# A change to a kernel

A Trainium2 kernel in raw Bass. Each change is traced through the code before it is run; then its result is given, and at the end why.

## The inputs

From the reference program:

~~~python
D_MODEL = 1024
BATCH = 1
SEQ = 512
DEPTH = 1
CHUNK = 64
Q_BLOCK = 128
N_MEM = 256
HEAD_DIM = 64
A_HEADS = 4
A_QK_DIM = HEAD_DIM
A_V_DIM = 2 * HEAD_DIM
B_HEADS = 8
B_DIM = HEAD_DIM
B_LEFT_CHUNKS = 8
B_BAND = B_LEFT_CHUNKS + 1
REL_CLIP = 128
C_HEADS = 4
C_DIM = 128
D_FF = 2816
ROPE_THETA = 10000.0
EPS = 1e-6
NEG = -1e30
N_BRANCH = 3
A_Q = A_HEADS * 2 * A_QK_DIM
A_V = A_HEADS * A_V_DIM
B_W = B_HEADS * B_DIM
C_W = C_HEADS * C_DIM
BRANCH_W = 512
IN_COLS = 2 * A_Q + A_V + 3 * B_W + C_W
_first_inputs = first_inputs
_narrow_inputs = first_inputs
MEM_LEN = 256
NSA_HEADS = 16
NSA_KV_GROUPS = 4
NSA_HPG = NSA_HEADS // NSA_KV_GROUPS
CMP_LEN = 32
CMP_STRIDE = 16
CMP_HIDDEN = 256
SEL_BLOCK = 64
SEL_TOPK = 8
WINDOW = 512
ROPE_THETA_2 = 500000.0
ROPE_DIM = HEAD_DIM // 4
RNN_WIDTH = D_MODEL
RNN_BLOCKS = 16
RNN_BLOCK_DIM = RNN_WIDTH // RNN_BLOCKS
CONV_WIDTH = 4
RGLRU_C = 8.0
XATTN_HEADS = 4
XATTN_WIDTH = XATTN_HEADS * HEAD_DIM
D_FF_2 = 4 * D_MODEL
def setup_inputs(seed=0):
    out = dict(first_inputs(seed))
    for name, value in second_inputs(seed + 1).items():
        if name != "x":
            out[name + "_2"] = value
    return out
def setup_inputs(seed=0):
    import zlib
    import numpy as np
    out = dict(_drawn_inputs(seed))
    spreads = {}
    factors = {'mem_2': 8.0,
     'g_mix_2': 8.0,
     'w_in_2': 8.0,
     'cmp_pos_k_2': 8.0,
     'cmp_pos_v_2': 64.0,
     'w_cmp_k1_2': 8.0,
     'w_cmp_k2_2': 8.0,
     'w_cmp_v1_2': 8.0,
     'w_cmp_v2_2': 8.0,
     'conv_w_2': 64.0,
     'conv_b_2': 64.0,
     'w_rg_a_2': 64.0,
     'b_rg_a_2': 64.0,
     'w_rg_i_2': 64.0,
     'b_rg_i_2': 64.0,
     'rg_lambda_2': 64.0,
     'g_mem_2': 8.0,
     'w_mem_kv_2': 8.0,
     'w_xo_2': 8.0,
     'w_o_2': 8.0,
     'g_mlp_2': 64.0,
     'g_final_2': 8.062,
     'w_up_2': 6.456,
     'w_down_2': 5.896}
    for name, (base, spread) in spreads.items():
        noise = np.random.default_rng([zlib.crc32(name.encode()), seed]).standard_normal(out[name].shape)
        drawn = base * np.exp(spread * noise) if base else spread * noise
        out[name] = __import__('jax').numpy.asarray(drawn.astype(out[name].dtype))
    for name, factor in factors.items():
        out[name] = (out[name] * factor).astype(out[name].dtype)
    return out
~~~

## The kernel

This version passes the check below. Parts that the changes do not touch are left out, as marked.

~~~python
import math
from contextlib import ExitStack
import numpy as np
import concourse.bass as bass
from concourse import mybir
F32 = mybir.dt.float32
F32R = mybir.dt.float32r
ACT = mybir.ActivationFunctionType
ALU = mybir.AluOpType
AX = mybir.AxisListType
P = 128
T = 512
TT = T // P
D = 1024
DC = D // P
MEM = 256
MT = MEM // P
# ... lines 18 to 22 left out
NCMP = 31
NC32 = 32
HD = 64
# ... lines 26 to 48 left out
def shape_constants():
# ... lines 50 to 52 left out
        at, n = CST_COLS[name]
# ... lines 54 to 77 left out
    ang = (np.arange(NCMP) * 16 + 31)[:, None].astype(f) * inv2
# ... lines 79 to 85 stand in the diff
        top = [16512]
        peak = [0]
        def place(name, shape, dt=F32, at=None):
            size = 4
            for n in shape[1:]:
                size *= n
            off = top[0] if at is None else at
            t = nc.alloc_sbuf_tensor_at(name, shape, dt, offset=off)
            if at is None:
                top[0] += (size + 31) // 32 * 32
                peak[0] = max(peak[0], top[0])
                assert top[0] <= 229344, (name, top[0])
            return t
# ... lines 99 to 112 left out
        m2v = place("m2v", [P, MT, 256])
# ... lines 114 to 118 left out
        kcT = place("kcT", [P, 2, NC32])
        vcp = place("vcp", [P, 4, HD])
        norm_at = top[0]
# ... lines 122 to 132 left out
        def C(name):
            at, n = CST_COLS[name]
            return cst[:, at:at + n]
# ... lines 136 to 138 left out
        ident = C("ident")
# ... lines 140 to 153 left out
        QZ = [place(f"QZ{s}", [P, T]) for s in range(4)]
# ... lines 155 to 159 left out
        QT = place("QT", [P, 4, T])
# ... lines 161 to 171 left out
        Z = [place(f"Z{s}", [P, 4, T]) for s in range(2)]
# ... lines 173 to 176 left out
        kct = place("kct", [NCMP, 4, HD])
        crn = place("crn", [NCMP, 4, 4, 8])
        top[0] = arena
        xc = place("xc", [P, DC, T])
        rg = place("rg", [P, DC, T])
        gi = place("gi", [P, DC, T])
        av = place("av", [P, DC, T])
        wrg = [place(f"wrg{s}", [P, DC, P]) for s in range(2)]
        xp = [place(f"xp{s}", [P, T + 4], at=norm_at + 2080 * s) for s in range(2)]
# ... lines 186 to 192 stand in the diff
        PT2_at = top[0]
# ... lines 194 to 210 left out
        ps = [ctx.enter_context(nc.psum_tensor(f"ps{b}", [P, T], F32)) for b in range(8)]
# ... lines 212 to 217 left out
        mm_free = [sem(f"mm_free{b}") for b in range(8)]
# ... lines 219 to 230 left out
        stages = {}
# ... lines 232 to 244 left out
        def quad_stage(name, its, w, c0, step=512, off=256):
            stage(name, its, [cols_of(w, c0, step), cols_of(w, c0 + off, step)], [(8, 256)] * 2, range(4), [1, 3])
        def down_stage(name, its, w, r0, nk):
            src = [lambda i, s=s: rows(w)[:, r0:r0 + nk, bass.ds(i * 256 + 128 * s, 128)] for s in range(2)]
# ... lines 249 to 253 left out
        W2 = a["w_in_2"][0]
# ... lines 255 to 263 left out
                  [(8, 256), (4, 256)], range(4), [1, 3])
# ... lines 265 to 272 stand in the diff
        tok_stage("kwv", 1, W2, 2048)
        stage("qx", 1, [cols_of(W2, 4656, 0), cols_of(W2, 2560, 0, 48)], [(8, 256), (8, 48)], (0, 1, 2), [1, 2])
        quad_stage("m0", 2, W2, 4912)
        stage("xo", 1, [cols_of(a["w_xo_2"][0], 0, 0, 512), cols_of(a["w_xo_2"][0], 512, 0, 512)], [(2, 512)] * 2, range(8), [3, 7])
# ... lines 277 to 298 left out
        G0, at = {}, 0
# ... lines 300 to 303 left out
        for n, tiles, chunks in (("mk", MT, 4), ("m2", 0, 2), ("aq", 4, 4), ("ak", 4, 4), ("bq", 4, 4),
                                 ("bk", 4, 4), ("cq", 4, 4), ("q0", 4, 4), ("q1", 4, 4), ("kk", 4, 4)):
# ... lines 306 to 308 left out
        red0, at = {}, 0
        for n, c in (("mk", MT), ("aq", 4), ("ak", 4), ("bq", 4), ("bk", 4), ("cq", 4)):
            red0[n] = at
# ... lines 312 to 318 stand in the diff
        cmp_rb, cmp_h, cmp_hid, cmp_o, cmp_copied, cmp_rope, cmp_turn = (sem(x) for x in (
            "cmp_rb", "cmp_h", "cmp_hid", "cmp_o", "cmp_copied", "cmp_rope", "cmp_turn"))
        xp_ready, xc_ready, rg_full, rg_sig, rg_u = (sem(x) for x in ("xp_ready", "xc_ready", "rg_full", "rg_sig", "rg_u"))
        m2_copied, lam_sum, lam_exp, y_done, y2_done, merged = (sem(x) for x in ("m2_copied", "lam_sum", "lam_exp", "y_done", "y2_done", "merged"))
        vc_step, xp_zero, sp_in, sp_exp, sp_ready = (sem(x) for x in ("vc_step", "xp_zero", "sp_in", "sp_exp", "sp_ready"))
        rg_a, rg_t, rg_m2, rg_mult = (sem(x) for x in ("rg_a", "rg_t", "rg_m2", "rg_mult"))
        out_ready, acc_zero, qz_zero, vc_done, wrg_zero = (sem(x) for x in ("out_ready", "acc_zero", "qz_zero", "vc_done", "wrg_zero"))
        attn_at = {}
        atc = [0, 0, 0, 0]
        for n, its, steps, turns, maps, groups in (("A", 2, 16, 8, 2, 2), ("B", 4, 8, 8, 2, 1), ("C", 2, 8, 8, 2, 2),
# ... lines 329 to 366 left out
        def pool_squares(pool, j, first=False):
# ... lines 368 to 370 left out
            with pool.Fori(0, DC // 2) as i:
                for s in range(2):
                    pool.wait_ge(sq_ready, i * 2 + (8 * j + s + 1))
                    pool.wait_ge(sq_used, i * 2 + (8 * j + s + 2))
                    pool.tensor_tensor(acc[:, :], acc[:, :], sqb[s][:, :], ALU.add).then_inc(sq_used, 1)
        @block.gpsimd
        def _(pool):
            pool.memset(ones[:, :], 1.0).then_inc(pool_cst, 1)
            pool.memset(eps[:, :], EPS).then_inc(pool_cst, 1)
            pool.memset(kcT[:, :, :], 0.0).then_inc(pool_cst, 1)
# ... lines 381 to 391 stand in the diff
                    pool.wait_ge(o_free, O_RING + attn_at["B"]["O0"])
                else:
                    pool.wait_ge(s_masked, attn_at["B"]["S0"] + 4 * (h - 1))
# ... lines 395 to 403 stand in the diff
                pool.dma_start(w1c[m][:, :, :], a[f"w_cmp_{n}1_2"][0].rearrange("(m p) n -> p m n", p=P)).then_inc(cmp_in, 16)
                pool.dma_start(w2c[:, m, :, :], a[f"w_cmp_{n}2_2"][0].rearrange("(c p) n -> p c n", p=P)).then_inc(cmp_in, 16)
            for m in range(2):
# ... lines 407 to 414 stand in the diff
            pool.wait_ge(wrg_zero, 2)
            for m, n in enumerate("ai"):
# ... lines 417 to 422 stand in the diff
                pool.wait_ge(qz_zero, 4 + z)
# ... lines 424 to 432 stand in the diff
            def __init__(self, eng, sem_):
                self.eng, self.sem, self.n, self.i, self.per = eng, sem_, 0, None, 0
            def __call__(self, ins):
                ins.then_inc(self.sem, 1)
                self.n += 1
                self.eng.wait_ge(self.sem, self.n if self.i is None else self.i * self.per + self.n)
# ... lines 439 to 455 left out
        def free_after(S, b, i):
            return i + (S["m0"][b] + 2)
# ... lines 458 to 631 left out
        def dve_attention(dve, order, name, stage_in, mask_of, gate_of=None):
# ... lines 633 to 706 left out
        def pe_cols(pe, S, banks, rh, rl, ready, n=T, width_=P):
            def body(i):
                for s in range(2):
                    nk, nc_ = S["shp"][s]
                    pe.wait_ge(w_lo[s], i + (S["k0"] + 1))
                    for g, b in enumerate(banks[s]):
                        pe.wait_ge(mm_free[b], free_before(S, b, i))
                        for kc in range(nk):
                            at = kc * nc_ + g * P
                            if g == 0:
                                ready(pe, s, kc)
                            mm = mm3(pe, ps[b][:, 0:n], whi[s][:, at:at + P], wlo[s][:, at:at + P],
                                     rh(i, s, kc), rl(i, s, kc), kc == 0, kc == nk - 1)
                        mm.then_inc(mm_full[b], 1)
            loop(pe, S["its"], body)
# ... lines 722 to 771 left out
        hh = lambda i, s, kc: hH[:, kc, :]
        hl = lambda i, s, kc: hL[:, kc, :]
        gh = lambda i, s, kc: gH[:, kc, :]
        gl = lambda i, s, kc: gL[:, kc, :]
        QUAD = [(0, 1), (2, 3)]
# ... lines 777 to 789 left out
        def pv_rows(ob, r0, val, src, start=True, stop=True):
# ... lines 791 to 814 left out
        def pe_compress(pe):
            pe.wait_ge(cmp_in, 64)
            for m in range(2):
# ... lines 818 to 825 left out
                for g in range(4):
                    for hc in range(2):
# ... lines 828 to 839 stand in the diff
# ... lines 840 to 845 left out
        def _(pe):
# ... lines 847 to 865 left out
            def mem_ready(m):
                def ready(pe_, s, kc):
                    pe_.wait_ge(mem_lo, 8 * m + kc + 1)
# ... lines 869 to 882 stand in the diff
            pe_toks(pe, stages["av"], 0, hH, hL, no_wait)
            pe_turn(pe, "ak", tk_cols, 4)
# ... lines 885 to 890 stand in the diff
            pe_toks(pe, stages["bv"], 0, hH, hL, no_wait)
# ... lines 892 to 895 left out
            pe_toks(pe, stages["cq"], 0, hH, hL, no_wait)
            pe_turn(pe, "cq", tk_cols, 4)
# ... lines 898 to 903 stand in the diff
                        pe_.wait_ge(o_lo, 4 * n + kc + 1)
                pe_cols(pe, stages[f"gate{n}"], QUAD,
# ... lines 906 to 921 stand in the diff
                    pe_turn(pe, "q0", k2_cols, 4)
            pe_toks(pe, stages["ksv"], 0, hH, hL, no_wait)
            pe_turn(pe, "q1", k2_cols, 4)
            pe_toks(pe, stages["kwv"], 0, hH, hL, no_wait)
# ... lines 926 to 941 left out
            for aa in range(2):
                def k_of(i, h, m, n, aa=aa):
                    return kcT[:, aa, :] if m == "c" else kT2[:, (2 if m == "w" else 0) + aa, 0:n]
                pe_attention(pe, f"N{aa}", lambda i, h, m, q: QZ2[h][:, q * P:(q + 1) * P], k_of, pv_n(aa))
# ... lines 946 to 951 stand in the diff
                pe.wait_ge(w_lo[s], S["k0"] + 1)
                for g in range(4):
                    b = 4 * s + g
                    pe.wait_ge(mm_free[b], free_before(S, b, 0))
                    for kc in range(2):
                        pe.wait_ge(ox_lo, kc + 1)
                        at = kc * 512 + g * P
# ... lines 959 to 964 stand in the diff
                pe_cols(pe, stages[f"mu{half}"], QUAD, hh, hl, hset_ready("g_mlp"))
                pe_cols(pe, stages[f"md{half}"], [(0,), (2,)], gh, gl, gready(f"m{half}"))
# ... lines 967 to 1017 left out
        def act_quad(act, name, evac, after=None):
            S = stages[name]
            def body(i):
                for b in range(4):
                    act.wait_ge(mm_full[b], full(S, b, i))
                    evac(i, b)
                    if b % 2 == 1:
                        act_split(act, S, b // 2, i)
                if after:
                    after(i)
            loop(act, S["its"], body)
# ... lines 1029 to 1056 left out
        def _(act):
# ... lines 1058 to 1068 left out
            for s in range(2):
                act.wait_ge(w_raw[s], 16)
                act.activation(whi[s][:, :], wraw[s][:, :], ACT.Copy).then_inc(w_hi[s], 1)
            for m in range(2):
                for c in range(DC):
                    n = 4 * m + c // 2
                    act.wait_ge(mem_turned, n + 1)
                    act.activation(mH[m][:, c, :], ps[n % 4][:, (c % 2) * MEM:(c % 2 + 1) * MEM], ACT.Copy,
# ... lines 1077 to 1082 stand in the diff
            act_split(act, stages["m2"], 0, 0)
            S = stages["m2"]
            for t in range(MT):
                act.wait_ge(mm_full[t], full(S, t, 0))
                act.activation(m2v[:, t, :], ps[t][:, 256:512], ACT.Copy).then_inc(m2_copied, 1)
                act.activation(tkM[:, t, 0:256], ps[t][:, 0:256], ACT.Copy).then_inc(mm_free[t], 1)
# ... lines 1089 to 1100 stand in the diff
                    act_turned(act, "aq", 4, lambda c: QT[:, c, :])
                act_tok_norm(act, name, TT, 8, tk)
            act_split(act, stages["av"], 0, 0)
# ... lines 1104 to 1109 stand in the diff
                    act_turned(act, "bq", 4, lambda c: QT[:, c, :], gs[:, 1:2])
# ... lines 1111 to 1115 left out
            act_split(act, stages["cq"], 0, 0)
# ... lines 1117 to 1122 stand in the diff
                for c in range(4):
                    act.activation(oH[n % 2][:, c, :], oT[:, 4 * n + c, :], ACT.Copy).then_inc(o_hi, 1)
            act.wait_ge(o_free, O_RING + attn_at["C"]["O0"] + 4)
# ... lines 1126 to 1144 left out
            def resid_evac(name, j):
                S = stages[name]
                def evac(i, b):
                    act.wait_ge(mm_free[b], free_after(S, b, i))
                    act.wait_ge(sq_used, 8 * j + 4 * i + b + 1)
# ... lines 1150 to 1155 stand in the diff
                act_down(act, f"dn2{half}", NORM["final"] if half else None)
            act_norm_scale(act, "final")
            for c in range(DC):
# ... lines 1159 to 1165 stand in the diff
                    if m and not hc:
                        act.wait_ge(cmp_o, 1)
                    act.activation(hid[:, hc, :], ps[4 + hc][:, 0:4 * NCMP], ACT.Gelu_apprx_tanh).then_inc(cmp_hid, 1)
# ... lines 1169 to 1180 stand in the diff
                    act.wait_ge(xc_ready, c - 1)
                act.activation(xp[c % 2][:, 3:T + 3], ps[b][:, :], ACT.Copy).then_inc(mm_free[b], 1)
            act.wait_ge(xp_zero, 2)
            act_quad(act, "xr", x_evac)
            act.wait_ge(sp_in, 1)
            act.activation(sp8[:, 1, :], sp8[:, 0, :], ACT.Exp, scale=-1.0).then_inc(sp_exp, 1)
# ... lines 1187 to 1190 left out
            act.wait_ge(sp_ready, 1)
            act.wait_ge(rg_sig, 16)
            for c in range(DC):
# ... lines 1194 to 1204 stand in the diff
                    if used + n >= 2:
                        act.wait_ge(merged, used + n - 1)
# ... lines 1207 to 1212 stand in the diff
                    act_turned(act, "q0", 4, lambda c: q2[:, c, :], 0.125)
                act_plain_toks(act, "q", n, lambda t: tk2[:, t, :].rearrange("p (j g d) -> p g j d", g=2, j=4),
                               src=lambda t: ps[t][:, :].rearrange("p (g j d) -> p g j d", g=2, j=4))
# ... lines 1216 to 1226 left out
            for g in range(2):
                act.wait_ge(mm_full[g], full(S, g, 0))
                act.activation(qx[:, g, :], ps[g][:, :], ACT.Copy, scale=0.125).then_inc(mm_free[g], 1)
# ... lines 1230 to 1233 left out
            act_turned(act, "kk", 4, lambda c: kT2[:, c, :])
# ... lines 1235 to 1240 stand in the diff
            act_quad(act, "m0", gate_evac(8))
            S = stages["xo"]
            for s in range(2):
                for g in range(4):
                    b = 4 * s + g
                    act.wait_ge(mm_full[b], full(S, b, 0))
                    act.activation(yx[:, b, :], ps[b][:, :], ACT.Copy).then_inc(mm_free[b], 1)
# ... lines 1248 to 1253 stand in the diff
            for half in range(2):
# ... lines 1255 to 1323 left out
        def dve_quad(dve, name, work=None):
            S = stages[name]
            def body(i):
                for b in range(4):
                    if work:
                        work(i, b)
                    if b % 2 == 1:
                        dve_split(dve, S, b // 2, i)
            loop(dve, S["its"], body)
        def dve_tok_norm(dve, order, name, tiles, heads, tkb, rope=None):
# ... lines 1334 to 1376 left out
        def _(dve):
# ... lines 1378 to 1392 left out
            for m in range(2):
                dve.wait_ge(mem_sd, m + 1)
                order(dve.reciprocal(st[:, 72 + 2 * m:74 + 2 * m], st[:, 68 + 2 * m:70 + 2 * m]))
                for t in range(MT):
                    ins = dve.tensor_scalar(memx[m][:, t, :], memx[m][:, t, :], st[:, 72 + 2 * m + t:73 + 2 * m + t], None, ALU.mult)
# ... lines 1398 to 1404 left out
            for m in range(2):
                for c in range(DC):
                    n = 4 * m + c // 2
                    dve.wait_ge(mem_hi, 2 * n + 2)
                    dve.scalar_tensor_tensor(mL[m][:, c, :], ps[n % 4][:, (c % 2) * MEM:(c % 2 + 1) * MEM],
                                             V("mem_norm" if m == 0 else "g_mem", c), f32(mH[m][:, c, :]),
# ... lines 1411 to 1420 stand in the diff
            dve.wait_ge(lam_exp, 1)
# ... lines 1422 to 1427 stand in the diff
                if scale != 1.0:
# ... lines 1429 to 1441 left out
            def stage_a(i):
                for h in range(2):
                    for m in range(2):
                        r = slice(HD * m, HD * m + HD)
                        ins = dve.tensor_copy(QZ[2 * h + m][r, :], QT[r, i * 2 + h, :])
                ins.then_inc(staged, 1)
            after_turns("ak", "av")
# ... lines 1449 to 1454 stand in the diff
            for s in range(2):
# ... lines 1456 to 1467 left out
            def stage_c(i):
                dve.wait_ge(pv_done, M_(attn_at["C"], i, 0) + PV_RING)
                for h in range(2):
                    dve.tensor_copy(QZ[h][:, :], QT[:, i * 2 + h, :])
# ... lines 1472 to 1477 stand in the diff
                    dve.tensor_tensor(oL[n % 2][:, c, :], oT[:, 4 * n + c, :], f32(oH[n % 2][:, c, :]), ALU.subtract).then_inc(o_lo, 1)
            split_o(0)
            split_o(1)
            for n in range(3):
                S = stages[f"gate{n}"]
                def body(i, S=S, n=n):
                    dve_split(dve, S, 0, i)
                    for g in range(2):
# ... lines 1486 to 1490 left out
                        if n:
                            dve.wait_ge(mm_free[2 + g], free_after(S, 2 + g, i))
                            ins = dve.tensor_tensor(yc, yc, gt[g][:, :], ALU.add)
# ... lines 1494 to 1501 left out
            def resid(name):
                S = stages[name]
                def work(i, b):
                    dve.wait_ge(mm_full[b], full(S, b, i))
                    x_ = xT[:, 4 * i + b, :]
# ... lines 1507 to 1512 stand in the diff
                dve_down(dve, f"dn2{half}", 0.5)
            dve_norm_scale(dve, order, "final")
# ... lines 1515 to 1540 stand in the diff
            L = lambda n: sp8[:, n, :]
            order(dve.tensor_scalar(L(5), V("rg_lambda", 0, 8), -1.0, None, ALU.mult))
            dve.tensor_tensor(L(0), L(5), V("rg_lambda", 0, 8), ALU.max).then_inc(sp_in, 1)
            def conv(i, b):
# ... lines 1545 to 1548 left out
                for k in range(1, 4):
                    ins = dve.scalar_tensor_tensor(xc[:, c, :], xp[c % 2][:, k:T + k], w(k), xc[:, c, :], ALU.mult, ALU.add)
# ... lines 1551 to 1568 left out
            dve.tensor_scalar(L(7), L(4), 8.0, None, ALU.mult).then_inc(sp_ready, 1)
# ... lines 1570 to 1572 left out
            for c in range(DC):
# ... lines 1574 to 1591 stand in the diff
# ... lines 1592 to 1601 left out
            for aa in range(2):
                def stage_n(i, aa=aa):
                    for h in range(4):
                        r = slice(HD * (h // 2), HD * (h // 2) + HD)
                        ins = dve.tensor_copy(QZ2[h][r, :], q2[r, 4 * aa + 2 * i + h % 2, :])
# ... lines 1607 to 1611 left out
            def stage_x(i):
                for h in range(2):
                    r = slice(HD * h, HD * h + HD)
# ... lines 1615 to 1620 stand in the diff
            def merge(S, used, src, last):
                def work(i, b):
                    c = 4 * i + b
                    dve.wait_ge(mm_free[b], free_after(S, b, i))
                    dve.tensor_tensor(src[:, c, :], src[:, c, :], sgm[c % 2][:, :], ALU.mult).then_inc(merged, 1)
                    dve.wait_ge(merged, used + c + 1)
                    ins = dve.tensor_tensor(yacc[:, c, :], yacc[:, c, :], src[:, c, :], ALU.add)
                    if last:
                        ins.then_inc(y2_done, 1)
                return work
            dve_quad(dve, "m0", merge(stages["m0"], 8, yn, False))
            for s in range(2):
                dve_split(dve, stages["xo"], s, 0)
# ... lines 1634 to 1639 stand in the diff
# ... lines 1640 to 1664 left out
_INS = ("x", "mem", "ffn1_wg", "ffn1_wu", "ffn1_wd", "w_in", "w_mem_kv", "w_gate", "w_branch", "w_out",
        "ffn2_wg", "ffn2_wu", "ffn2_wd", "mem_2", "w_in_2", "w_cmp_k1_2", "w_cmp_k2_2", "w_cmp_v1_2", "w_cmp_v2_2",
        "w_rg_a_2", "w_rg_i_2", "w_mem_kv_2", "w_xo_2", "w_o_2", "w_up_2", "w_down_2")
def lay_out(inputs):
    arrays = {n: np.ascontiguousarray(inputs[n]) for n in _INS}
    vec = np.zeros((P, NVEC), np.float32)
    def put(name, a):
        at, n = VEC_COLS[name]
# ... lines 1673 to 1676 left out
    for name, src in (("ffn1_norm", "ffn1_norm"), ("mix_norm", "mix_norm"), ("mem_norm", "mem_norm"),
                      ("ffn2_norm", "ffn2_norm"), ("final_norm", "final_norm"), ("g_mix", "g_mix_2"),
                      ("g_mem", "g_mem_2"), ("g_mlp", "g_mlp_2"), ("g_final", "g_final_2"), ("a_sub", "a_sub_norm"),
                      ("c_q", "c_q_norm"), ("c_k", "c_k_norm"), ("b_gate", "b_gate"), ("conv_w", "conv_w_2"),
                      ("conv_b", "conv_b_2"), ("b_rg_a", "b_rg_a_2"), ("b_rg_i", "b_rg_i_2"), ("rg_lambda", "rg_lambda_2"),
                      ("pos_k", "cmp_pos_k_2"), ("pos_v", "cmp_pos_v_2")):
        put(name, by_chunk(g[src]))
    for name, src in (("b_q", "b_q_norm"), ("b_k", "b_k_norm")):
# ... lines 1685 to 1687 left out
    put("a_kg", np.broadcast_to(g["a_k_norm"].reshape(1, HD), (P, HD)))
    arrays["vec"] = vec
    arrays["cst"] = shape_constants()
# ... lines 1691 to 1700 stand in the diff
    arrays = lay_out(inputs)
    nc = bacc.Bacc("TRN2", target_bir_lowering=False, num_devices=1)
    make(nc, arrays)
    r = run_bass_kernel_spmd(nc, [{f"in_{n}": v for n, v in arrays.items()}], core_ids=[0])
    return r.results[0]["out_0"]
~~~

## The check

Each version is built for the chip and then run in the instruction-level simulator with its race detector on. The run must end, and the outputs must be finite and agree with the reference within bounds. A version can fail by a data race, a semaphore race, a deadlock, NaN or inf, wrong values, a read of memory that it has not written, or a refusal by the build. The simulator fills memory that was never written with NaN and refuses most reads of bytes that still belong to an earlier tile.

## Change 1, to the kernel above

~~~diff
--- before.py
+++ after.py
@@ -79,7 +79,7 @@
     put("cosC", np.cos(ang).astype(f))
     put("sinC", np.sin(ang).astype(f))
     return out
-def build(nc, a, out):
+def build(nc, a, out, stop=None):
     ctx = ExitStack()
     with ctx:
         sem = lambda name: ctx.enter_context(nc.semaphore(name))
@@ -186,7 +186,7 @@
         rt2 = [place(f"rt2{s}", [P, T], at=norm_at + 4160 + 2048 * s) for s in range(2)]
         sp8 = place("sp8", [P, 8, 8], at=norm_at + 8256)
         gg = place("gg", [P, DC, T], at=xT_at)
-        sgm = [place(f"sgm{s}", [P, T], at=norm_at + 4160 + 2048 * s) for s in range(2)]
+        sgm = [place(f"sgm{s}", [P, T], at=norm_at + 2080 * s) for s in range(2)]
         yacc = xc
         top[0] = arena + 16384
         QZ2 = [place(f"QZn{s}", [P, T]) for s in range(4)]
@@ -265,8 +265,8 @@
         quad_stage("wo", 2, a["w_out"][0], 0)
         ffn_stages(2, a["ffn2_wg"][0], a["ffn2_wu"][0], a["ffn2_wd"][0])
         quad_stage("kc", 1, W2, 1024)
+        quad_stage("gr", 2, W2, 3632)
         quad_stage("xr", 2, W2, 2608)
-        quad_stage("gr", 2, W2, 3632)
         quad_stage("m1", 2, W2, 4912 + 1024)
         tok_stage("q", 2, W2, 0)
         tok_stage("ksv", 1, W2, 1536)
@@ -312,7 +312,8 @@
             at += c
         spill = nc.dram_tensor("residual", (P, DC * T), F32, kind="Internal").ap()
         sp_out, spilled, spill_back = sem("sp_out"), sem("spilled"), sem("spill_back")
-        bias_in, z_in, cmp_in, rg_in = sem("bias_in"), sem("z_in"), sem("cmp_in"), sem("rg_in")
+        bias_in, cmp_in, rg_in = sem("bias_in"), sem("cmp_in"), sem("rg_in")
+        z_in = [sem(f"z_in{m}") for m in range(2)]
         xt_ready, x_turned, mem_norm_ready, mem_lo, mem_turned, mem_hi, mem_sd, mem_sq = (sem(x) for x in (
             "xt_ready", "x_turned", "mem_norm_ready", "mem_lo", "mem_turned", "mem_hi", "mem_sd", "mem_sq"))
         o_hi, o_lo, ox_hi, ox_lo, out_copied, out_turned = (sem(x) for x in ("o_hi", "o_lo", "ox_hi", "ox_lo", "out_copied", "out_turned"))
@@ -381,11 +382,13 @@
             pool.memset(vcp[:, :, :], 0.0).then_inc(pool_cst, 1)
             pool.memset(diag[:, 0, 0:2], 0.0).then_inc(sq_used, 2)
             pool_squares(pool, 0)
+            if stop == "mk": return
             pool_squares(pool, 1)
             for z in range(4):
                 half = slice(64, 128) if z % 2 == 0 else slice(0, 64)
                 pool.wait_ge(sq_used, 2 + 16) if z == 0 else pool.wait_ge(qz_zero, z)
                 pool.memset(QZ[z][half, :], 0.0).then_inc(qz_zero, 1)
+            if stop in ("aq", "ak", "av", "bq"): return
             for h in range(8):
                 b = bias2[h % 2]
                 if h < 2:
@@ -395,9 +398,11 @@
                 pool.dma_start(b[:, :], a["rel"][h]).then_inc(bias_in, 16)
                 pool.wait_ge(bias_in, 16 * (h + 1))
                 pool.tensor_tensor(b[:, T - P:T], b[:, T - P:T], C("mask_chunk")[:, T - P:T], ALU.add).then_inc(bias_ready, 1)
+            if stop in ("gate0", "wo"): return
             pool_squares(pool, NORM["ffn2"])
             pool_squares(pool, NORM["final"])
             pool_squares(pool, NORM["g_mix"])
+            if stop == "kc": return
             pool.wait_ge(h_lo, 8 * (HSET["g_mix"] + 1))
             pool.dma_start(spill, xT[:, :, :].rearrange("p c t -> p (c t)")).then_inc(spilled, 16)
             for m, n in enumerate("kv"):
@@ -407,8 +412,8 @@
                 for g in range(4):
                     pool.wait_ge(mm_free[2 * m + g // 2], 1 + stages["kc"]["m0"][2 * m + g // 2] + 1)
                     src = kcv[64 * (g % 2):64 * (g % 2) + 64, 2 * m + g // 2, :]
-                    pool.dma_start(Z[m][0:64, g, :], src).then_inc(z_in, 16)
-                    pool.dma_start(Z[m][64:128, g, 0:T - 1], src[:, 1:T]).then_inc(z_in, 16)
+                    pool.dma_start(Z[m][0:64, g, :], src).then_inc(z_in[m], 16)
+                    pool.dma_start(Z[m][64:128, g, 0:T - 1], src[:, 1:T]).then_inc(z_in[m], 16)
             pool.wait_ge(vc_done, 1)
             for m in range(2):
                 pool.memset(wrg[m][:, :, :], 0.0).then_inc(wrg_zero, 1)
@@ -417,6 +422,7 @@
                 w = a[f"w_rg_{n}_2"][0].rearrange("(c b) i j -> b i c j", b=2)
                 for b in range(2):
                     pool.dma_start(wrg[m][64 * b:64 * b + 64, :, 64 * b:64 * b + 64], w[b]).then_inc(rg_in, 16)
+            if stop in ("xr", "gr", "m1", "q"): return
             pool.wait_ge(mm_free[3], 1 + stages["m1"]["m0"][3] + 2)
             for z in range(4):
                 half = slice(64, 128) if z < 2 else slice(0, 64)
@@ -424,9 +430,11 @@
                 pool.memset(QZ2[z][half, :], 0.0).then_inc(qz_zero, 1)
             pool.wait_ge(qz_zero, 8)
             pool.memset(PTc[:, :], 0.0).then_inc(qz_zero, 1)
+            if stop in ("m0", "xo", "m2g"): return
             pool.wait_ge(pv_done, PV_RING + attn_at["X"]["M0"])
             pool.wait_ge(spilled, 16)
             pool.dma_start(xT[:, :, :].rearrange("p c t -> p (c t)"), spill).then_inc(spill_back, 16)
+            if stop == "wo2": return
             pool_squares(pool, NORM["g_mlp"])
             pool_squares(pool, NORM["g_final"])
         class Order:
@@ -828,12 +836,11 @@
                         mm = pe.matmul(ps[6 + m][0:NCMP, g * HD:(g + 1) * HD], hid[:, hc, g * NCMP:(g + 1) * NCMP],
                                        w2c[:, m, hc, :], start=hc == 0, stop=hc == 1)
                 mm.then_inc(cmp_o, 1)
-                if m == 0:
-                    pe.wait_ge(cmp_rope, 1)
-                    for aa in range(2):
-                        mm = pe.transpose(ps[6][:, 256 + aa * NC32:256 + aa * NC32 + NCMP],
-                                          kct[:, 2 * aa:2 * aa + 2, :].rearrange("p g d -> p (g d)"), ident[0:NCMP, 0:NCMP])
-                    mm.then_inc(cmp_turn, 1)
+            pe.wait_ge(cmp_rope, 1)
+            for aa in range(2):
+                mm = pe.transpose(ps[6][:, 256 + aa * NC32:256 + aa * NC32 + NCMP],
+                                  kct[:, 2 * aa:2 * aa + 2, :].rearrange("p g d -> p (g d)"), ident[0:NCMP, 0:NCMP])
+            mm.then_inc(cmp_turn, 1)
         def pe_rg(pe):
             pe.wait_ge(rg_in, 64)
             for c in range(DC):
@@ -869,14 +876,17 @@
                 return ready
             pe.wait_ge(mem_lo, 16)
             pe_toks(pe, stages["mk"], 0, mH[0], mL[0], mem_ready(0), MT)
+            if stop == "mk0": return
             pe_toks(pe, stages["mv"], 0, mH[0], mL[0], no_wait, MT)
             pe_turn(pe, "mk", mem_cols, 4, MT)
             pe_toks(pe, stages["m2"], 0, mH[1], mL[1], no_wait, MT)
             pe_turn(pe, "m2", mem_cols, 2, MT)
             pe.wait_ge(turn_free, 6)
             pe_norm(pe, "ffn1")
+            if stop == "up10": return
             pe_ffn(pe, 1, "ffn1")
             pe_norm(pe, "mix")
+            if stop == "aq": return
             pe_toks(pe, stages["aq"], 0, hH, hL, hset_ready("mix"))
             pe_toks(pe, stages["ak"], 0, hH, hL, no_wait)
             pe_turn(pe, "aq", tk_cols, 4)
@@ -885,6 +895,7 @@
             pe_attention(pe, "A", lambda i, h, m, q: QZ[2 * h + m][:, q * P:(q + 1) * P],
                          lambda i, h, m, n: KT[:, i * 2 + h, 0:n], pv_a)
             attention_over(pe, "A")
+            if stop == "bq": return
             pe_toks(pe, stages["bq"], 0, hH, hL, no_wait)
             pe_toks(pe, stages["bk"], 0, hH, hL, no_wait)
             pe_turn(pe, "bq", tk_cols, 4)
@@ -898,6 +909,7 @@
             pe_attention(pe, "C", lambda i, h, m, q: QZ[h][:, q * P:(q + 1) * P],
                          lambda i, h, m, n: mkT[:, i * 2 + h, :], pv_c)
             attention_over(pe, "C")
+            if stop == "gate0": return
             for n in range(3):
                 def ready(pe_, s, kc, n=n):
                     if s == 1:
@@ -906,16 +918,20 @@
                         lambda i, s, kc, n=n: hH[:, kc, :] if s == 0 else oH[n % 2][:, kc, :],
                         lambda i, s, kc, n=n: hL[:, kc, :] if s == 0 else oL[n % 2][:, kc, :], ready)
             pe_cols(pe, stages["wo"], QUAD, hh, hl, hset_ready("y1"))
+            if stop == "up20": return
             pe_norm(pe, "ffn2")
             pe_ffn(pe, 2, "ffn2")
             pe_norm(pe, "final")
             pe_norm(pe, "g_mix")
+            if stop == "kc": return
             pe_cols(pe, stages["kc"], QUAD, hh, hl, hset_ready("g_mix"))
+            pe_cols(pe, stages["gr"], QUAD, hh, hl, no_wait)
             pe_compress(pe)
+            if stop == "xr": return
             pe_cols(pe, stages["xr"], QUAD, hh, hl, no_wait)
             pe_rg(pe)
-            pe_cols(pe, stages["gr"], QUAD, hh, hl, no_wait)
             pe_cols(pe, stages["m1"], QUAD, hh, hl, no_wait)
+            if stop == "q": return
             for n in range(2):
                 pe_toks(pe, stages["q"], n, hH, hL, no_wait)
                 if n:
@@ -946,6 +962,7 @@
             pe_attention(pe, "X", lambda i, h, m, q: QZ2[2 * h][:, q * P:(q + 1) * P],
                          lambda i, h, m, n: m2kT[:, i, :], pv_x)
             attention_over(pe, "X")
+            if stop == "m0": return
             pe_cols(pe, stages["m0"], QUAD, hh, hl, no_wait)
             S = stages["xo"]
             for s in range(2):
@@ -959,6 +976,7 @@
                         mm = mm3(pe, ps[b][:, :], whi[s][:, at:at + P], wlo[s][:, at:at + P], oxH[:, kc, :], oxL[:, kc, :], kc == 0, kc == 1)
                     mm.then_inc(mm_full[b], 1)
             pe_cols(pe, stages["m2g"], QUAD, hh, hl, no_wait)
+            if stop == "wo2": return
             pe_cols(pe, stages["wo2"], QUAD, hh, hl, hset_ready("y2"))
             pe_norm(pe, "g_mlp")
             for half in range(2):
@@ -1077,6 +1095,7 @@
                                    scale=V("mem_norm" if m == 0 else "g_mem", c)).then_inc(mem_hi, 1)
             act_split(act, stages["mk"], 0, 0)
             act_tok_norm(act, "mk", MT, 4, tkM)
+            if stop == "mk0": return
             act_split(act, stages["mv"], 0, 0)
             act_plain_toks(act, "mv", 0, lambda t: mv[:, t, :], MT)
             act_turned(act, "mk", 4, lambda c: mkT[:, c, :], V("c_k"), MEM)
@@ -1089,12 +1108,14 @@
             act_split(act, S, 1, 0)
             act_turned(act, "m2", 2, lambda c: m2kT[:, c, :], 1.0, MEM)
             act_norm(act, "ffn1")
+            if stop == "up10": return
             for half in range(2):
                 act_ffn_up(act, 1, half)
                 act_down(act, f"dn1{half}", NORM["mix"] if half else None)
             act.wait_ge(lam_sum, 1)
             act.activation(lamw[:, 2:4], lamw[:, 0:2], ACT.Exp).then_inc(lam_exp, 1)
             act_norm(act, "mix")
+            if stop == "aq": return
             for n, name in enumerate(("aq", "ak")):
                 act_split(act, stages[name], 0, 0)
                 if n:
@@ -1104,6 +1125,7 @@
             act_plain_toks(act, "av", 0, lambda t: Vt[:, t, :])
             act_turned(act, "ak", 4, lambda c: KT[:, c, :])
             act_attention(act, "A", None)
+            if stop == "bq": return
             for n, name in enumerate(("bq", "bk")):
                 act_split(act, stages[name], 0, 0)
                 if n:
@@ -1117,6 +1139,7 @@
             act_tok_norm(act, "cq", TT, 4, tk)
             act_turned(act, "cq", 4, lambda c: QT[:, c, :], gs[:, 2:3])
             act_attention(act, "C", lambda i, g: oT[:, i * 2 + (8 + g), :])
+            if stop == "gate0": return
             def split_o(n):
                 if n == 2:
                     act.wait_ge(mm_full[3], full(stages["gate0"], 3, 3))
@@ -1150,6 +1173,7 @@
                     act.activation(sqb[b % 2][:, :], xT[:, 4 * i + b, :], ACT.Square).then_inc(sq_ready, 1)
                 return evac
             act_quad(act, "wo", resid_evac("wo", NORM["ffn2"]))
+            if stop == "up20": return
             act_norm(act, "ffn2")
             for half in range(2):
                 act_ffn_up(act, 2, half)
@@ -1159,7 +1183,10 @@
                 act.wait_ge(h_tmp, 8 * NORM["final"] + c + 1)
                 act_sq(act, NORM["g_mix"], c)
             act_norm(act, "g_mix")
+            if stop == "kc": return
             act_quad(act, "kc", lambda i, b: act.activation(kcv[:, b, :], ps[b][:, :], ACT.Copy).then_inc(mm_free[b], 1))
+            act.wait_ge(spilled, 16)
+            act_quad(act, "gr", lambda i, b: act.activation(gg[:, 4 * i + b, :], ps[b][:, :], ACT.Gelu_apprx_tanh).then_inc(mm_free[b], 1))
             for m in range(2):
                 for hc in range(2):
                     act.wait_ge(cmp_h, 2 * m + hc + 1)
@@ -1169,12 +1196,11 @@
                 act.wait_ge(cmp_o, m + 1)
                 dst = kct[:, :, :] if m == 0 else vcp[0:NCMP, :, :]
                 act.activation(dst, ps[6 + m][0:NCMP, 0:256].rearrange("p (g d) -> p g d", g=4), ACT.Copy).then_inc(cmp_copied, 1)
-                if m == 0:
-                    act.wait_ge(cmp_turn, 1)
-                    act.activation(kcT[:, :, 0:NCMP], ps[6][:, 256:256 + 2 * NC32].rearrange("p (a n) -> p a n", a=2)[:, :, 0:NCMP],
-                                   ACT.Copy).then_inc(vc_step, 1)
+            act.wait_ge(cmp_turn, 1)
+            act.activation(kcT[:, :, 0:NCMP], ps[6][:, 256:256 + 2 * NC32].rearrange("p (a n) -> p a n", a=2)[:, :, 0:NCMP], ACT.Copy)
             act.wait_ge(cmp_copied, 2)
             act.activation(lamw[:, 6:7], lamw[:, 4:5], ACT.Copy).then_inc(vc_done, 1)
+            if stop == "xr": return
             def x_evac(i, b):
                 c = 4 * i + b
                 if c >= 2:
@@ -1194,11 +1220,6 @@
                 act.activation(av[:, c, :], rg[:, c, :], ACT.Exp, scale=sp8[:, 6, c:c + 1]).then_inc(rg_a, 1)
                 act.wait_ge(rg_a, c + 1)
                 act.activation(rg[:, c, :], rg[:, c, :], ACT.Tanh, scale=sp8[:, 7, c:c + 1]).then_inc(rg_t, 1)
-            act.wait_ge(spilled, 16)
-            act_quad(act, "gr", lambda i, b: act.activation(gg[:, 4 * i + b, :], ps[b][:, :], ACT.Gelu_apprx_tanh).then_inc(mm_free[b], 1))
-            for c in range(DC):
-                act.wait_ge(rg_m2, c + 1)
-                act.activation(rg[:, c, :], rg[:, c, :], ACT.Sqrt).then_inc(rg_mult, 1)
             def gate_evac(used):
                 def evac(i, b):
                     n = 4 * i + b
@@ -1207,6 +1228,10 @@
                     act.activation(sgm[n % 2][:, :], ps[b][:, :], ACT.Sigmoid).then_inc(mm_free[b], 1)
                 return evac
             act_quad(act, "m1", gate_evac(0))
+            for c in range(DC):
+                act.wait_ge(rg_m2, c + 1)
+                act.activation(rg[:, c, :], rg[:, c, :], ACT.Sqrt).then_inc(rg_mult, 1)
+            if stop == "q": return
             for n in range(2):
                 act_split(act, stages["q"], 0, n)
                 if n:
@@ -1235,6 +1260,7 @@
             for aa in range(2):
                 act_attention(act, f"N{aa}", lambda i, g, aa=aa: yn[:, 4 * aa + 2 * g + i, :])
             act_attention(act, "X", lambda i, g: ox[:, i, :])
+            if stop == "m0": return
             act.wait_ge(o_free, O_RING + attn_at["X"]["O0"] + 2)
             for c in range(2):
                 act.activation(oxH[:, c, :], ox[:, c, :], ACT.Copy).then_inc(ox_hi, 1)
@@ -1248,6 +1274,7 @@
                 act_split(act, S, s, 0)
             act_quad(act, "m2g", gate_evac(16))
             act_hset(act, "y2", lambda c: act.wait_ge(y2_done, c + 1), lambda c: yacc[:, c, :])
+            if stop == "wo2": return
             act.wait_ge(spill_back, 16)
             act_quad(act, "wo2", resid_evac("wo2", NORM["g_mlp"]))
             act_norm(act, "g_mlp")
@@ -1411,10 +1438,12 @@
                                              ALU.mult, ALU.subtract).then_inc(mem_lo, 1)
             dve_split(dve, stages["mk"], 0, 0)
             dve_tok_norm(dve, order, "mk", MT, 4, tkM)
+            if stop == "mk0": return
             for n in ("mv", "m2"):
                 for s in range(2):
                     dve_split(dve, stages[n], s, 0)
             dve_norm(dve, order, "ffn1")
+            if stop == "up10": return
             for half in range(2):
                 dve_ffn_up(dve, 1, half)
                 dve_down(dve, f"dn1{half}", 0.5)
@@ -1422,6 +1451,7 @@
             order(dve.tensor_tensor(lamw[:, 4:5], lamw[:, 3:4], lamw[:, 2:3], ALU.subtract))
             dve.tensor_scalar(gs[:, 3:4], lamw[:, 4:5], -LAMBDA_INIT, None, ALU.add)
             dve_norm(dve, order, "mix")
+            if stop == "aq": return
             cos_, sin_ = (C(n).rearrange("p (q d) -> p q d", q=TT) for n in ("cosA", "sinA"))
             for r, (n, scale) in enumerate((("a_qg", HD ** -0.5), ("a_kg", 1.0))):
                 g_ = lambda a_, b_: V(n, a_, b_).unsqueeze(1).broadcast_to([P, TT, b_])
@@ -1449,6 +1479,7 @@
             dve.wait_ge(qz_zero, 4)
             mask1 = lambda t, n: C("mask_chunk")[:, T - n:T]
             dve_attention(dve, order, "A", stage_a, mask1)
+            if stop == "bq": return
             for name in ("bq", "bk"):
                 dve_split(dve, stages[name], 0, 0)
                 dve_tok_norm(dve, order, name, TT, 8, tk)
@@ -1472,6 +1503,7 @@
                     ins = dve.tensor_copy(vst[:, 2 * h:2 * h + 2, :], mv[:, :, bass.ds((i * 2 + h) * P, P)])
                 ins.then_inc(staged, 1)
             dve_attention(dve, order, "C", stage_c, lambda t, n: C("mask_chunk")[:, 0:n])
+            if stop == "gate0": return
             def split_o(n):
                 for c in range(4):
                     dve.wait_ge(o_hi, 4 * n + c + 1)
@@ -1507,6 +1539,7 @@
                     dve.tensor_tensor(x_, ps[b][:, :], x_, ALU.add).then_inc(mm_free[b], 1)
                 return work
             dve_quad(dve, "wo", resid("wo"))
+            if stop == "up20": return
             dve_norm(dve, order, "ffn2")
             for half in range(2):
                 dve_ffn_up(dve, 2, half)
@@ -1515,26 +1548,29 @@
             for c in range(DC):
                 dve.scalar_tensor_tensor(xT[:, c, :], xT[:, c, :], V("final_norm", c), ps[5][:, :], ALU.mult, ALU.mult).then_inc(h_tmp, 1)
             dve_norm(dve, order, "g_mix")
+            if stop == "kc": return
             for s in range(2):
                 dve_split(dve, stages["kc"], s, 0)
-            dve.wait_ge(z_in, 16 * 16)
-            for m in range(2):
+            def blocks(m):
+                dve.wait_ge(z_in[m], 16 * 8)
                 for k in range(16):
                     if m and not k:
                         dve.wait_ge(cmp_h, 2)
                     dve.tensor_scalar(RB[:, k, :, :], Z[m][:, :, 2 * k:2 * k + 16 * (NCMP - 1) + 1:16],
                                       V("pos_k" if m == 0 else "pos_v", k), None, ALU.add).then_inc(cmp_rb, 1)
-                if m == 0:
-                    dve.wait_ge(cmp_copied, 1)
-                    x1, x2 = kct[:, :, 0:8], kct[:, :, 8:16]
-                    c_ = C("cosC")[0:NCMP, :].unsqueeze(1).broadcast_to([NCMP, 4, 8])
-                    s_ = C("sinC")[0:NCMP, :].unsqueeze(1).broadcast_to([NCMP, 4, 8])
-                    r_ = [crn[:, n, :, :] for n in range(4)]
-                    for n, (x_, f_) in enumerate(((x1, c_), (x2, s_), (x2, c_), (x1, s_))):
-                        ins = dve.tensor_tensor(r_[n], x_, f_, ALU.mult)
-                    order(ins)
-                    dve.tensor_tensor(x1, r_[0], r_[1], ALU.subtract)
-                    dve.tensor_tensor(x2, r_[2], r_[3], ALU.add).then_inc(cmp_rope, 1)
+            dve_quad(dve, "gr", lambda i, b: blocks(0) if (i, b) == (1, 0) else None)
+            blocks(1)
+            dve.wait_ge(cmp_copied, 1)
+            x1, x2 = kct[:, :, 0:8], kct[:, :, 8:16]
+            c_ = C("cosC")[0:NCMP, :].unsqueeze(1).broadcast_to([NCMP, 4, 8])
+            s_ = C("sinC")[0:NCMP, :].unsqueeze(1).broadcast_to([NCMP, 4, 8])
+            r_ = [crn[:, n, :, :] for n in range(4)]
+            for n, (x_, f_) in enumerate(((x1, c_), (x2, s_), (x2, c_), (x1, s_))):
+                ins = dve.tensor_tensor(r_[n], x_, f_, ALU.mult)
+            order(ins)
+            dve.tensor_tensor(x1, r_[0], r_[1], ALU.subtract)
+            dve.tensor_tensor(x2, r_[2], r_[3], ALU.add).then_inc(cmp_rope, 1)
+            if stop == "xr": return
             dve.wait_ge(vc_done, 1)
             dve.memset(xp[0][:, 0:3], 0.0).then_inc(xp_zero, 1)
             dve.memset(xp[1][:, 0:3], 0.0).then_inc(xp_zero, 1)
@@ -1574,18 +1610,18 @@
                 dve.wait_ge(rg_t, c + 1)
                 order(dve.tensor_tensor(rt2[c % 2][:, :], av[:, c, :], av[:, c, :], ALU.mult))
                 dve.scalar_tensor_tensor(rg[:, c, :], rt2[c % 2][:, :], 1.0, rg[:, c, :], ALU.add, ALU.mult).then_inc(rg_m2, 1)
-            dve_quad(dve, "gr")
+            S1 = stages["m1"]
+            def merge1(i, b):
+                c = 4 * i + b
+                dve.wait_ge(mm_free[b], free_after(S1, b, i))
+                dve.tensor_tensor(gg[:, c, :], gg[:, c, :], sgm[c % 2][:, :], ALU.mult).then_inc(merged, 1)
+            dve_quad(dve, "m1", merge1)
             for c in range(DC):
                 dve.wait_ge(rg_mult, c + 1)
                 order(dve.tensor_tensor(gi[:, c, :], gi[:, c, :], rg[:, c, :], ALU.mult))
                 order(dve.tensor_tensor_scan(rg[:, c, :], av[:, c, :], gi[:, c, :], 0.0, ALU.mult, ALU.add))
                 order(dve.tensor_tensor(yacc[:, c, :], gg[:, c, :], rg[:, c, :], ALU.mult))
-            S1 = stages["m1"]
-            def merge1(i, b):
-                c = 4 * i + b
-                dve.wait_ge(mm_free[b], free_after(S1, b, i))
-                dve.tensor_tensor(yacc[:, c, :], yacc[:, c, :], sgm[c % 2][:, :], ALU.mult).then_inc(merged, 1)
-            dve_quad(dve, "m1", merge1)
+            if stop == "q": return
             for n in range(2):
                 dve_split(dve, stages["q"], 0, n)
                 dve_tok_rope(dve, order, f"q{n}", "q", n)
@@ -1615,6 +1651,7 @@
                     ins = dve.tensor_copy(QZ2[2 * h][r, :], qx[r, i, :])
                 ins.then_inc(staged, 1)
             dve_attention(dve, order, "X", stage_x, lambda t, n: C("mask_chunk")[:, 0:n])
+            if stop == "m0": return
             for c in range(2):
                 dve.wait_ge(ox_hi, c + 1)
                 dve.tensor_tensor(oxL[:, c, :], ox[:, c, :], f32(oxH[:, c, :]), ALU.subtract).then_inc(ox_lo, 1)
@@ -1634,6 +1671,7 @@
             dve_quad(dve, "m2g", merge(stages["m2g"], 16, yx, True))
             for c in range(DC):
                 dve_lo(dve, HSET["y2"], c, yacc[:, c, :])
+            if stop == "wo2": return
             dve.wait_ge(spill_back, 16)
             dve_quad(dve, "wo2", resid("wo2"))
             dve_norm(dve, order, "g_mlp")
@@ -1691,10 +1729,10 @@
     at = np.clip(np.arange(P)[:, None] + T - P - np.arange(T)[None, :], -P, P) + P
     arrays["rel"] = np.ascontiguousarray(g["b_rel_bias"][0][:, at])
     return arrays
-def make(nc, arrays):
+def make(nc, arrays, stop=None):
     a = {n: nc.dram_tensor(f"in_{n}", v.shape, mybir.dt.from_np(v.dtype), kind="ExternalInput").ap() for n, v in arrays.items()}
     out = nc.dram_tensor("out_0", (1, T, D), F32, kind="ExternalOutput").ap()
-    build(nc, a, out)
+    build(nc, a, out, stop)
 def kernel(**inputs):
     import concourse.bacc as bacc
     from concourse.bass_utils import run_bass_kernel_spmd
~~~

### Trace

1. Hunks in order.
   - `build` and `make` gain `stop=None`; every `if stop ...: return` depends on it.
   - `sgm` moves from `norm_at + 4160 + 2048 * s` to `norm_at + 2080 * s`, the bytes of `xp[s]`.
   - Stage `gr` moves before `xr`.
   - `z_in` becomes two semaphores: pool increments `z_in[m]`, DVE waits on it.
   - `pe_compress`: the transposes into `ps[6]` columns 256 and up move after both `m`.
   - PE order becomes kc, gr, compress, xr, rg, m1.
   - ACT: gr follows kc after the `spilled` wait; the kcT copy follows both `m` and loses `vc_step`; the Sqrt loop moves after m1.
   - DVE: `blocks(0)` sits inside gr, `blocks(1)` and the rope after it; `merge1` multiplies `gg`, not `yacc`, and the scan loop moves after m1.

2. The stop lines. `kernel` calls `make(nc, arrays)`, so `stop` is None. `stop == "mk"` is false, and `None in ("aq", ...)` is false. Every instruction is still emitted.

3. `z_in`. For each m, four values of g with two DMAs each give 8 × 16 = 128, which is `16 * 8`. The old total of 256 covered both m. Only the full count of one m's transfers meets each wait, so partial DMA increments are harmless. Closed by `dve.wait_ge(z_in[m], 16 * 8)`.

4. Can gr and compress deadlock?
   - `(i, b) == (1, 0)` needs a Python i. `x_evac` tests `if c >= 2` on the same kind of two-trip stage, so such a loop is unrolled.
   - DVE does the kc splits, then gr trip 0. At (1, 0) it waits for `z_in[0]` = 128. Pool issues those DMAs after ACT's kc evacuations, which wait for nothing from gr. `blocks(0)` raises `cmp_rb` to 16 without waiting on PE. The last gr splits follow.
   - `blocks(1)` waits for `cmp_h` 2, which PE gives after gr. PE's gr needs only splits already emitted and ACT's evacuations. ACT's evacuations need `spilled`, which pool raises after `h_lo`.
   - PE m=1 consumes the rest of `cmp_rb`. ACT copies m=0 (`cmp_copied` 1), DVE ropes, PE transposes and ACT copies kcT.
   - The chain has no cycle in the printed lines.

5. Does the later transpose damage `ps[6]`? The m=0 result in columns 0:256 is copied by ACT before `cmp_copied` 1, DVE's rope waits for that, and PE waits for `cmp_rope`. ACT may still read `ps[7]`, which is another bank. For m=1, PE rewrites `ps[4]` and `ps[5]` after m=0's output matmuls have consumed `hid`, hence after ACT's Gelu reads. `hid` is guarded by `act.wait_ge(cmp_o, 1)`. No conflict.

6. The dropped `vc_step` increment. No printed line waits on it; lines left out could. kcT's copy is followed on ACT's strict FIFO by the `vc_done` activation. Nothing more can be said from the print.

7. Does `gg` written early clobber `xT`? ACT has `act.wait_ge(spilled, 16)` before gr, and pool's spill follows `h_lo` at its full g_mix count. Those bytes are saved first.

8. New `sgm` over `xp`: `xp` holds 516 × 4 = 2064 bytes at a pitch of 2080, and `sgm` takes 2048. The last conv read feeds `xc_ready`, then pe_rg, then ACT's `rg_sig` 16 wait, all before m1. `rt2` at 4160 no longer overlaps m1. For the later m0 and m2g uses, the other occupants of the norm region are declared in lines left out.

9. `merged` in m1. For n = 0 and 1 ACT does not wait. For n = 2 it waits for 1, and for n = 7 it waits for 6. DVE increments once per c, so slot n % 2 is reused after its reader. The total of 8 matches `merge(..., 8, ...)`. The recurrence is then multiplied into a gated `gg`, which is the same product algebraically.

10. Which waits go with the moved scan loop? Formerly DVE ran the scans before `merge1`, so `merged` ≥ 6, needed by ACT's n = 7 evacuation, proved that every Sqrt, scan and read of `rg`, `gi` and `av` had finished. Now `merged` proves only that DVE passed the `rg_m2` loop. Who relied on it?

11. Pool does: `pool.wait_ge(mm_free[3], 1 + stages["m1"]["m0"][3] + 2)`, then `pool.memset(QZ2[z][half, :], 0.0)`. The value is `free_after(S, 3, 1)`, that is m0 + 3, the last m1 evacuation.
    - Addresses: `top[0] = arena`, then `xc` takes 8 × 512 × 4 = 16384 bytes, so `rg` spans arena+16384 to arena+32768.
    - `QZ2` starts at `top[0] = arena + 16384`, four tiles of 2048 bytes. So `QZ2[z]` is exactly `rg[:, z, :]` for z = 0 to 3.

12. Run it. ACT's n = 7 Sigmoid raises `mm_free[3]`. Pool passes and writes zeros into `rg[64:128, 0, :]`, next chunk 1 in the same half, then chunks 2 and 3 in partitions 0 to 63.
    - After that evacuation ACT emits `act.activation(rg[:, c, :], rg[:, c, :], ACT.Sqrt)` for c = 0 to 7.
    - DVE, after its last `merge1` and splits, multiplies `gi` by `rg`, scans into `rg` and reads it for `yacc`.
    - Pool's remaining waits are `wait_ge(qz_zero, 4 + z)`, which its own increments meet. Nothing orders pool after `rg_mult` or the scan, and nothing orders Sqrt after the memset.
    - The Trainium skill's overview says the engines run in parallel and synchronise only through semaphores; none stands here. Sqrt, scan and memset touch the same SBUF bytes unordered.

13. Could an earlier pool wait cover it? `vc_done` and `wrg_zero` come before the RG-LRU gates, and the memset follows only the m1 wait. No line closes it. `PTc` follows the memsets with only the `qz_zero` wait; its address is left out.

14. Weighing: the deadlock, `z_in`, bank and `sgm`/`xp` questions close on printed lines. The fault that remains is pool's clearing of `QZ2` over live `rg`, unordered on every schedule because the m1 evacuation no longer follows the recurrence. Wrong values could follow from zeroed halves, but the race detector should report the overlap first. The forecast is a data race between pool's memset and ACT's Sqrt or DVE's scan on `rg`.

Verdict before the run: it fails with a data race (chance of passing: 4 in 100).

### Result

The version read memory that it had not written, or went out of bounds.

~~~text
RuntimeError: Attempt to read data for sbuf tensor rg_136 (id: 93) accessed memory that's potentially conflicting with
  - QZn0_149 (line 93, 
~~~

## Trying a fix

Steps 11 and 12 found this: the cut message's reader `rg_136` (id 93) meets `QZn0_149`, allocated at line 93, in `place`, after pool's memset claimed the bytes. A repair needs a completion signal from the last scan iteration; pool must wait for it, and so should ACT before q.

~~~diff
--- before.py
+++ after.py
@@ -323,5 +323,5 @@
         m2_copied, lam_sum, lam_exp, y_done, y2_done, merged = (sem(x) for x in ("m2_copied", "lam_sum", "lam_exp", "y_done", "y2_done", "merged"))
         vc_step, xp_zero, sp_in, sp_exp, sp_ready = (sem(x) for x in ("vc_step", "xp_zero", "sp_in", "sp_exp", "sp_ready"))
-        rg_a, rg_t, rg_m2, rg_mult = (sem(x) for x in ("rg_a", "rg_t", "rg_m2", "rg_mult"))
+        rg_a, rg_t, rg_m2, rg_mult, rg_done = (sem(x) for x in ("rg_a", "rg_t", "rg_m2", "rg_mult", "rg_done"))
         out_ready, acc_zero, qz_zero, vc_done, wrg_zero = (sem(x) for x in ("out_ready", "acc_zero", "qz_zero", "vc_done", "wrg_zero"))
         attn_at = {}
@@ -425,4 +425,5 @@
             if stop in ("xr", "gr", "m1", "q"): return
             pool.wait_ge(mm_free[3], 1 + stages["m1"]["m0"][3] + 2)
+            pool.wait_ge(rg_done, DC)
             for z in range(4):
                 half = slice(64, 128) if z < 2 else slice(0, 64)
@@ -1232,4 +1233,5 @@
                 act.wait_ge(rg_m2, c + 1)
                 act.activation(rg[:, c, :], rg[:, c, :], ACT.Sqrt).then_inc(rg_mult, 1)
+            act.wait_ge(rg_done, DC)
             if stop == "q": return
             for n in range(2):
@@ -1621,5 +1623,6 @@
                 order(dve.tensor_tensor(gi[:, c, :], gi[:, c, :], rg[:, c, :], ALU.mult))
                 order(dve.tensor_tensor_scan(rg[:, c, :], av[:, c, :], gi[:, c, :], 0.0, ALU.mult, ALU.add))
-                order(dve.tensor_tensor(yacc[:, c, :], gg[:, c, :], rg[:, c, :], ALU.mult))
+                dve.tensor_tensor(yacc[:, c, :], gg[:, c, :], rg[:, c, :], ALU.mult).then_inc(rg_done, 1)
+                dve.wait_ge(rg_done, c + 1)
             if stop == "q": return
             for n in range(2):
~~~

`rg_done` reaches 8 only after the last read of `rg`, so the memset follows every Sqrt and scan. ACT's wait also keeps its q evacuations off `gi` and `av`, should left-out tiles share them. The scans need only `rg_mult`, raised before that wait, so no cycle forms. DVE keeps a completion wait per chunk. Remaining risks are one more semaphore, the dropped `vc_step` increment and the occupants of the moved `sgm` bytes. Chance of passing: 77 in 100.

The patched version passed the check.

The pass agrees with the cause: of the two new waits only pool's orders the `QZ2` memset behind the reads of `rg`. Nothing was run on a chip. The patch cures it, and the older `mm_free[3]` wait now adds no order, since DVE's `merge1` already waits for that count. ACT's wait before q rests on a guess at left-out tiles and was not tested alone. It holds back ACT's first q weight split until the scans are done. The dropped `vc_step` increment and the moved `sgm` did no harm in this run.

## Why change 1 failed

The check's own rule decides the case: the simulator refuses most reads of bytes that still belong to an earlier tile, and here the memset had written `QZ2` on those bytes before a read of `rg`. Before the change `merge1` stood behind the scan loop, and ACT's last m1 evacuation waited for `merged` ≥ 6, so pool's m1 wait covered every read of `rg`. After the change that wait can be met while Sqrts and scans on `rg` are still to come. A chip's results could be wrong too (not run): the Trainium skill's architecture overview calls unsynchronised access by parallel engines a real hazard. Zeroed halves of `rg` corrupt the recurrence, and a late scan spoils the zeros in `QZ2`.

The trace in hindsight. Steps 10 to 13 reach the cause, and their numbers hold.

Step 14 went wrong in the kind of failure: "the race detector should report the overlap first". That was assumed without comparing the kinds of refusal. The check states that the simulator "refuses most reads of bytes that still belong to an earlier tile", and here two differently named tensors own the same bytes. Step 12 had already put the memset ahead of the Sqrt and scan loops; carrying that order on to the first read of `rg` pointed to that refusal.

No step visited ACT's entry into the q stage, which also lost its order behind the scan loop when that loop moved after `dve_quad(dve, "m1", merge1)`. The patched version adds `act.wait_ge(rg_done, DC)` there; no printed line shows that it protects any bytes.

Step 14 also says that the `sgm`/`xp` question closes on printed lines. It does not: step 8 leaves the other occupants of the norm region at m0 and m2g to lines left out, and the body of `pe_rg`, on which its chain to `rg_sig` rests, is left out too.

To carry over. When a consumer loop moves behind a stage, list every wait on that stage's semaphores that frees memory at an overlapping offset. If the overlap is between two named tensors, ask whether the first read after the overwrite is refused as another tile's data before forecasting a race report.
